# A change to a kernel

A Trainium2 kernel in raw Bass. Each change is traced through the code before it is run; then its result is given, and at the end why.

## The inputs

From the reference program:

~~~python
D_MODEL = 1024
BATCH = 1
SEQ = 512
DEPTH = 2
CHUNK = 64
EPS = 1e-6
D_RNN = 1536
RNN_BLOCKS = 16
BLOCK_W = D_RNN // RNN_BLOCKS
CONV_WIDTH = 4
LRU_C = 8.0
HEAD_DIM = 64
N_Q_HEADS = D_MODEL // HEAD_DIM
N_KV_HEADS = 2
GROUP = N_Q_HEADS // N_KV_HEADS
WINDOW = 128
WINDOW_CHUNKS = WINDOW // CHUNK
KEYS_PER_BLOCK = WINDOW_CHUNKS * CHUNK
NEG_INF = -1e30
D_FF = ((8 * D_MODEL // 3 + 255) // 256) * 256
kernel_name = "yoco_rglru_swa_sink_alibi_sandwich"
_drawn_inputs = setup_inputs
def setup_inputs(seed: int = 0) -> dict:
    key = jax.random.key(seed)
    ks = jax.random.split(key, 24)
    n_a = DEPTH // 2
    n_b = DEPTH - n_a
    f32 = jnp.float32
    nrm = lambda k, shape, fan: jax.random.normal(k, shape, f32) * fan ** -0.5
    gain = lambda k, shape: 1.0 + 0.05 * jax.random.normal(k, shape, f32)
    a0 = jax.random.uniform(ks[9], (n_a, D_RNN), f32, 0.9, 0.999)
    sig = a0 ** (1.0 / LRU_C)
    return {
        "x": jax.random.normal(ks[0], (BATCH, SEQ, D_MODEL), f32),
        "a_w_in": nrm(ks[1], (n_a, D_MODEL, 2 * D_RNN), D_MODEL),
        "a_conv_w": nrm(ks[2], (n_a, CONV_WIDTH, D_RNN), CONV_WIDTH),
        "a_conv_b": 0.01 * jax.random.normal(ks[3], (n_a, D_RNN), f32),
        "a_w_rg": nrm(ks[4], (n_a, RNN_BLOCKS, BLOCK_W, BLOCK_W), BLOCK_W),
        "a_b_rg": 0.01 * jax.random.normal(ks[5], (n_a, RNN_BLOCKS, BLOCK_W), f32),
        "a_w_ig": nrm(ks[6], (n_a, RNN_BLOCKS, BLOCK_W, BLOCK_W), BLOCK_W),
        "a_b_ig": 0.01 * jax.random.normal(ks[7], (n_a, RNN_BLOCKS, BLOCK_W), f32),
        "a_lam": jnp.log(sig / (1.0 - sig)),
        "a_w_out": nrm(ks[8], (n_a, D_RNN, D_MODEL), D_RNN),
        "kv_norm": gain(ks[10], (D_MODEL,)),
        "w_kv": nrm(ks[11], (D_MODEL, 2 * N_KV_HEADS * HEAD_DIM), D_MODEL),
        "b_w_q": nrm(ks[12], (n_b, D_MODEL, N_Q_HEADS * HEAD_DIM), D_MODEL),
        "b_sinks": jax.random.normal(ks[13], (n_b, N_Q_HEADS), f32),
        "b_w_o": nrm(ks[14], (n_b, N_Q_HEADS * HEAD_DIM, D_MODEL), N_Q_HEADS * HEAD_DIM),
        "ffn_w_gu": nrm(ks[15], (DEPTH, D_MODEL, 2 * D_FF), D_MODEL),
        "ffn_w_down": nrm(ks[16], (DEPTH, D_FF, D_MODEL), D_FF),
        "mix_pre": gain(ks[17], (DEPTH, D_MODEL)),
        "mix_post": gain(ks[18], (DEPTH, D_MODEL)),
        "ffn_pre": gain(ks[19], (DEPTH, D_MODEL)),
        "ffn_post": gain(ks[20], (DEPTH, D_MODEL)),
    }
def setup_inputs(seed=0):
    import zlib
    import numpy as np
    out = dict(_drawn_inputs(seed))
    spreads = {}
    factors = {'a_b_rg': 23.658, 'a_b_ig': 8.0}
    for name, (base, spread) in spreads.items():
        noise = np.random.default_rng([zlib.crc32(name.encode()), seed]).standard_normal(out[name].shape)
        drawn = base * np.exp(spread * noise) if base else spread * noise
        out[name] = __import__('jax').numpy.asarray(drawn.astype(out[name].dtype))
    for name, factor in factors.items():
        out[name] = (out[name] * factor).astype(out[name].dtype)
    return out
~~~

## The kernel

This version passes the check below. Parts that the changes do not touch are left out, as marked.

~~~python
import concourse.bass as bass
from concourse import mybir
from contextlib import ExitStack
F32 = mybir.dt.float32
F32R = mybir.dt.float32r
BF16 = mybir.dt.bfloat16
I32 = mybir.dt.int32
ALU = mybir.AluOpType
ACT = mybir.ActivationFunctionType
AX = mybir.AxisListType
P = 128
D, S, R, FF = 1024, 512, 1536, 2816
DC, RC, FC = D // P, R // P, FF // P
TC = S // P
BW = 96
HD, HEADS, CHUNK = 64, 16, 64
EPS = 1e-6
MASKED = 1e33
W_COLS = 1024
# ... lines 20 to 22 left out
T_DN = [T_GU[0] + 2 * FC, 0]
T_KV = T_DN[0] + FC
T_Q = T_KV + 2
T_O = T_Q + DC
T_GU[1] = T_O + DC
T_DN[1] = T_GU[1] + 2 * FC
T_END = T_DN[1] + FC
LAST_K = 4
RI_AT = [0, 256, 640 - 128]
RI_PAIRS = [[0, 1], [0, 1, 2], [1, 2]]
RI_COLS = 896
# ... lines 34 to 45 stand in the diff
    t -= 4
    while t >= 0 and is_gate_tile(t):
        t -= 4
    return t
def dmas_of(t):
    return 2 if T_Q <= t < T_GU[1] else 1
# ... lines 52 to 61 left out
        self.sem, self.n = sem, 0
# ... lines 63 to 66 left out
def trunk(nc, x, a_w_in, a_conv_w, a_conv_b, a_w_rg, a_b_rg, a_w_ig, a_b_ig, a_lam, a_w_out,
          kv_norm, w_kv, b_w_q, b_sinks, b_w_o, ffn_w_gu, ffn_w_down,
          mix_pre, mix_post, ffn_pre, ffn_post, out):
    at = {"top": (nc.sbuf_base + 63) // 64 * 64}
    def sb(name, shape, dt=F32, offset=None):
        n = 2 if dt == BF16 else 4
        for d in shape[1:]:
            n *= d
        if offset is None:
            offset = at["top"]
            at["top"] += (n + 31) // 32 * 32
        at[name] = offset
        return nc.alloc_sbuf_tensor_at(name, shape, dt, offset=offset)
# ... lines 80 to 82 left out
    raw = sb("raw", [P, 4, W_COLS])
    w_hi = sb("w_hi", [P, 4, W_COLS], F32R)
    w_lo = sb("w_lo", [P, 4, W_COLS], F32R)
# ... lines 86 to 90 left out
    ident = sb("ident", [P, P])
# ... lines 92 to 96 left out
    rnn = sb("rnn", [P, R_ROWS])
    half_b = sb("half_b", [P, 2 * RC])
# ... lines 99 to 105 stand in the diff
    U = at["top"]
    y_hi = sb("y_hi", [P, RC, S], F32R)
    y_lo = sb("y_lo", [P, RC, S], F32R)
    xc = sb("xc", [P, 3, S])
    xc_hi = sb("xc_hi", [P, 3, S], F32R)
    xc_lo = sb("xc_lo", [P, 3, S], F32R)
    t_u = sb("t_u", [P, 3, S])
    t_i = sb("t_i", [P, 3, S])
    e_u = sb("e_u", [P, 3, S])
    root01 = sb("root01", [P, 2, S])
    gate = sb("gate", [P, 3, S], F32, at["work"])
    root2 = sb("root2", [P, S], F32, at["work"] + 3 * S * 4)
# ... lines 118 to 125 stand in the diff
    hid_f = sb("hid_f", [P, FC, 2, S], F32, U)
    end_f = at["top"]
# ... lines 128 to 146 stand in the diff
    win_v = a_w_in[0].rearrange("(k p) (g m c) -> p k g m c", p=P, g=2, c=P)
    wout_v = a_w_out[0].rearrange("(k p) n -> k p n", p=P)
# ... lines 149 to 151 left out
    q_v = b_w_q[0].rearrange("(k p) (g m d) -> p k g m d", p=P, g=2, d=HD)
    o_v = b_w_o[0].rearrange("(g m d) n -> g m d n", g=2, d=HD)
# ... lines 154 to 158 left out
    last_tile = [T_OUT + RC - 1, T_DN[0] + FC - 1, T_O + DC - 1, T_DN[1] + FC - 1]
    with ExitStack() as ctx:
        ps = ctx.enter_context(nc.psum_tensor("ps", [P, 8, S], F32))
        def bank(b):
            return ps[:, b, :]
        def acc(t):
# ... lines 165 to 171 stand in the diff
        gain_landed = sem("gain_landed")
        post_landed = sem("post_landed")
# ... lines 174 to 182 left out
        params_ready = sem("params_ready")
# ... lines 184 to 189 left out
        w_hi_ready = sem("w_hi_ready")
        w_lo_ready = sem("w_lo_ready")
        tiles_done = sem("tiles_done")
        acc_ready = sem("acc_ready")
# ... lines 194 to 213 left out
        silu_ready = sem("silu_ready")
        hid_ready = sem("hid_ready")
# ... lines 216 to 222 stand in the diff
        v_ready = sem("v_ready")
        q_read = sem("q_read")
        qhi_ready = sem("qhi_ready")
        qlo_ready = sem("qlo_ready")
        s_ready = sem("s_ready")
        s_read = sem("s_read")
        max_ready = sem("max_ready")
        p_exp = sem("p_exp")
        den_ready = sem("den_ready")
        p0_ready = sem("p0_ready")
        p1_ready = sem("p1_ready")
        pt_ready = sem("pt_ready")
        phi_ready = sem("phi_ready")
        plo_ready = sem("plo_ready")
        o_ready = sem("o_ready")
        ohi_ready = sem("ohi_ready")
        olo_ready = sem("olo_ready")
# ... lines 240 to 245 left out
        def _(sp):
            def raw_free(t):
                if raw_before(t) >= 0:
                    sp.wait_ge(w_lo_ready, raw_before(t) + 1)
            def chunks(t, src):
                raw_free(t)
                dst = raw[:, t % 4, :].rearrange("p (k n) -> p k n", n=P)
                sp.dma_start(dst, src).then_inc(raw_landed[t % 4], 16)
            def rows(t, src):
                raw_free(t)
                sp.dma_start(raw[:, t % 4, :], src).then_inc(raw_landed[t % 4], 16)
            def load_in(t):
                g, p = t // 8, t % 8
                half, m = (1, 3 * g + p) if p < 3 else (0, 3 * g + p - 3)
                chunks(t, win_v[:, :, half, m, :])
            def load_gates(t):
# ... lines 262 to 264 left out
                else:
                    sp.wait_ge(w_lo_ready, t - 8 + 1)
                for b, r0, n, k, p0 in ri_parts:
                    lo = RI_AT[k] + BW * b
                    sp.dma_start(ri_raw[p0:p0 + n, which, lo:lo + BW], rg_v[which][r0:r0 + n, b, g, :])\
                        .then_inc(ri_landed[which], 16)
            def load_gains(b):
                if b == 0:
                    sp.wait_ge(w_lo_ready, T_OUT)
# ... lines 274 to 313 left out
            for m in range(DC):
                t = T_O + m
                raw_free(t)
                for g in range(2):
                    sp.dma_start(raw[HD * g:HD * g + HD, t % 4, :], o_v[g, m, :, :]).then_inc(raw_landed[t % 4], 16)
# ... lines 319 to 326 left out
        def _(pool):
            steps = Count(pool_steps)
            def then(ins):
                pool.wait_ge(pool_steps, steps.inc(ins))
            nc.gpsimd.memset(eps[:, :], EPS)
            nc.gpsimd.memset(ones_row[:, :], 1.0)
            then(nc.gpsimd.memset(ident[:, :], 0.0))
            nc.gpsimd.affine_select(out=ident[:, :], in_=ident[:, :], compare_op=ALU.not_equal, fill=1.0, base=0,
                                    pattern=[[-1, P]], channel_multiplier=1).then_inc(ident_ready, 1)
# ... lines 336 to 342 stand in the diff
                pool.wait_ge(gelu_ready, c + 1)
                pool.wait_ge(state_ready, c + 1)
                nc.gpsimd.tensor_tensor(t_i[:, j, :], t_i[:, j, :], gate[:, j, :], ALU.mult).then_inc(y_ready, 1)
                pool.wait_ge(yhi_ready, c + 1)
                nc.gpsimd.tensor_tensor(y_lo[:, c, :], t_i[:, j, :], y_hi[:, c, :].bitcast(F32), ALU.subtract)\
                    .then_inc(ylo_ready, 1)
            def scale_rows(t):
                pool.wait_ge(raw_landed[t % 4], raw_count(t))
                col = R_KV if t < T_Q else R_Q
# ... lines 352 to 372 stand in the diff
                if t >= T_END:
                    return
                if is_gate_tile(t):
                    which = t % 8 - R_TILE
                    act.wait_ge(ri_landed[which], 96 * (t // 8 + 1))
                elif T_KV <= t < T_O:
                    act.wait_ge(raw_scaled, scaled_index(t) + 1)
                else:
                    act.wait_ge(raw_landed[t % 4], raw_count(t))
                if t >= 4:
                    act.wait_ge(tiles_done, t - 3)
                if is_gate_tile(t):
                    nc.scalar.copy(w_hi[:, t % 4, 0:RI_COLS], ri_raw[:, t % 8 - R_TILE, :]).then_inc(w_hi_ready, 1)
                else:
                    nc.scalar.copy(w_hi[:, t % 4, :], raw[:, t % 4, :]).then_inc(w_hi_ready, 1)
# ... lines 388 to 392 left out
            def x_high(b, t):
                act.wait_ge(turned, TC * (b + 1) + t + 1)
                nc.scalar.copy(x_hi[:, :, t * P:(t + 1) * P], turned_in(t)).then_inc(xhi_ready, 1)
# ... lines 396 to 419 left out
            nc.scalar.activation(sp_t[:, 1, :], sp_t[:, 0, :], ACT.Exp, scale=-1.0).then_inc(lam_exp, 1)
            def tanh_i(g):
                for j in range(3):
                    c = 3 * g + j
                    act.wait_ge(tiles_done, 8 * g + I_TILE + 1)
# ... lines 425 to 498 left out
            def post(b, t):
                act.wait_ge(acc_ready, TC * b + t + 1)
# ... lines 501 to 524 left out
            def ffn(f):
                def silu(n):
                    act.wait_ge(tiles_done, T_GU[f] + 2 * n + 1)
                    nc.scalar.activation(hid_f[:, n, 1, :], bank(2 * n % 8), ACT.Silu).then_inc(silu_ready, 1)
                def hid_high(n):
                    act.wait_ge(hid_ready, FC * f + n + 1)
                    nc.scalar.copy(hid[:, n, 0, :], hid_f[:, n, 1, :]).then_inc(hidhi_ready, 1)
# ... lines 532 to 537 left out
                for k in range(FC - LAST_K):
                    split_hi(T_DN[f] + k + 3)
                    if k == 0:
                        hid_high(FC - 1)
# ... lines 542 to 603 stand in the diff
            for t in range(TC):
                post(3, t)
        @block.vector
        def _(dve):
            v = nc.vector
            steps = Count(dve_steps)
            def then(ins):
                dve.wait_ge(dve_steps, steps.inc(ins))
            def split_lo(t):
                if t >= T_END:
                    return
                dve.wait_ge(w_hi_ready, t + 1)
                if is_gate_tile(t):
                    v.tensor_tensor(w_lo[:, t % 4, 0:RI_COLS], ri_raw[:, t % 8 - R_TILE, :],
                                    w_hi[:, t % 4, 0:RI_COLS].bitcast(F32), ALU.subtract).then_inc(w_lo_ready, 1)
                else:
                    v.tensor_tensor(w_lo[:, t % 4, :], raw[:, t % 4, :], w_hi[:, t % 4, :].bitcast(F32), ALU.subtract)\
                        .then_inc(w_lo_ready, 1)
# ... lines 622 to 630 left out
            def normalise_x(t):
# ... lines 632 to 636 left out
                v.scalar_tensor_tensor(out=work[:, t % 2, :], in0=h[:, t, :], scalar=r, in1=acc(3), op0=ALU.mult,
                                       op1=ALU.mult).then_inc(hn_ready, 1)
# ... lines 639 to 650 left out
            v.tensor_copy(rnn[:, :], ps[:, 3, 0:R_ROWS]).then_inc(rnn_ready, 1)
# ... lines 652 to 657 left out
            def parameters():
# ... lines 659 to 665 left out
                for n in (11, 9, 7, 5, 3, 1):
                    then(v.tensor_tensor(sp_t[:, 0, :], sp_t[:, 0, :], sp_t[:, 2, :], ALU.mult))
                    then(v.tensor_scalar(sp_t[:, 0, :], sp_t[:, 0, :], 1.0 / n, None, ALU.add))
                then(v.tensor_tensor(sp_t[:, 0, :], sp_t[:, 0, :], sp_t[:, 1, :], ALU.mult))
                then(v.tensor_scalar(sp_t[:, 0, :], sp_t[:, 0, :], 2.0, None, ALU.mult))
                then(v.tensor_tensor(sp_t[:, 0, :], sp_t[:, 0, :], sp_t[:, 3, :], ALU.add))
                v.tensor_scalar(sp2[:, :], sp_t[:, 0, :], 2.0, None, ALU.mult)
                v.tensor_scalar(sp4[:, :], sp_t[:, 0, :], -4.0, None, ALU.mult)
                dve.wait_ge(params_landed, 16 * 8)
# ... lines 675 to 685 stand in the diff
                    v.scalar_tensor_tensor(out=t_i[:, j, :], in0=t_i[:, j, :], scalar=1.0, in1=xc[:, j, :],
                                           op0=ALU.add, op1=ALU.mult).then_inc(gated_xc, 1)
            def recurrence(g, j):
                c = 3 * g + j
                dve.wait_ge(roots_ready, c + 1)
                v.scalar_tensor_tensor(out=t_u[:, j, :], in0=e_u[:, j, :], scalar=1.0, in1=t_u[:, j, :],
                                       op0=ALU.add, op1=ALU.mult)
# ... lines 693 to 698 left out
            def conv(g, j):
                c = 3 * g + j
                src = bank((12 * g + j) % 8)
                dve.wait_ge(tiles_done, 8 * g + j + 1)
# ... lines 703 to 707 left out
                for back in (1, 2, 3):
                    tap = R_CONV_W + RC * (3 - back) + c
                    ins = v.scalar_tensor_tensor(out=xc[:, j, back:], in0=src[:, 0:S - back], scalar=rnn[:, tap:tap + 1],
# ... lines 711 to 757 left out
            def after_pre(b, t):
# ... lines 759 to 761 left out
                if b == 1:
                    v.tensor_scalar(work[:, 1, :], h[:, t, :], r, None, ALU.mult).then_inc(hn_ready, 1)
# ... lines 764 to 766 left out
                v.scalar_tensor_tensor(out=work[:, 1, :], in0=h[:, t, :], scalar=r, in1=gpre[:, :], op0=ALU.mult,
                                       op1=ALU.mult).then_inc(hn_ready, 1)
# ... lines 769 to 788 left out
            def ffn(f):
                def gated(n):
                    dve.wait_ge(tiles_done, T_GU[f] + 2 * n + 2)
# ... lines 792 to 804 left out
                for k in range(FC - LAST_K):
                    split_lo(T_DN[f] + k + 3)
                    if k == 0:
                        gated(FC - 1)
                    if k == 1:
# ... lines 810 to 900 stand in the diff
            for t in range(TC):
                after_post(3, t)
        @block.tensor
        def _(pe):
            def products(out_ps, hi_w, lo_w, hi_x, lo_x, first, final):
                nc.tensor.matmul(out_ps, hi_w, hi_x, start=first, stop=False)
                nc.tensor.matmul(out_ps, hi_w, lo_x, start=False, stop=False)
                return nc.tensor.matmul(out_ps, lo_w, hi_x, start=False, stop=final)
            def tile_ready(t):
                pe.wait_ge(w_lo_ready, t + 1)
# ... lines 911 to 916 left out
            def rows(t, tok, hi, lo, first, final):
                for half in range(2):
                    n = slice(half * S, half * S + S)
                    nc.tensor.matmul(bank(2 * tok + half), hi, w_hi[:, t % 4, n], start=first, stop=False)
                    nc.tensor.matmul(bank(2 * tok + half), hi, w_lo[:, t % 4, n], start=False, stop=False)
                for half in range(2):
                    n = slice(half * S, half * S + S)
                    ins = nc.tensor.matmul(bank(2 * tok + half), lo, w_hi[:, t % 4, n], start=False, stop=final)
                return ins
# ... lines 926 to 930 left out
            def token_half(b, i, first_tile, half):
# ... lines 932 to 934 left out
                pe.wait_ge(xlo_ready, TC * (b + 1) + 2 * half + 2)
                ins = columns(t, i, tok=slice(half * S // 2, (half + 1) * S // 2))
                if half == 1:
                    ins.then_inc(tiles_done, 1)
            def down(b, first_tile, n_tiles, hi, lo, order, bank_free, k_ready):
                for k in range(n_tiles - LAST_K):
                    tile_ready(first_tile + k)
                    k_ready(k)
                    for t in order:
                        if k == 0:
                            bank_free(t)
                        tok = slice(t * P, (t + 1) * P)
                        ins = rows(first_tile + k, t, hi(k)[:, tok], lo(k)[:, tok], k == 0, False)
                    ins.then_inc(tiles_done, 1)
            def drain(b, t, ks, first_tile, n_tiles, hi, lo, k_ready):
                tok = slice(t * P, (t + 1) * P)
                for k in ks:
# ... lines 952 to 955 left out
                    if t == TC - 1:
                        ins.then_inc(tiles_done, 1)
# ... lines 958 to 1005 left out
            def gate_bank_free(n, g):
# ... lines 1007 to 1012 left out
                before, j = (n - 8) // 12, (n - 8) % 12
                sem_of = [conv_ready, gelu_ready, tr_ready, ti_ready][j // 3]
                pe.wait_ge(sem_of, 3 * before + j % 3 + 1)
            def block_gates(g, which):
# ... lines 1017 to 1020 left out
                for m in range(3):
                    n = 12 * g + 6 + 3 * which + m
                    gate_bank_free(n, g)
                    ks = RI_PAIRS[m]
# ... lines 1025 to 1028 left out
                ins.then_inc(tiles_done, 1)
            for g in range(4):
                for p in range(6):
# ... lines 1032 to 1035 left out
                    columns(8 * g + p, (12 * g + p) % 8).then_inc(tiles_done, 1)
# ... lines 1037 to 1050 left out
            def ffn(f):
                token_half(2 * f, 3, T_GU[f], 1)
                for n in range(2, FC):
                    if n >= 4:
                        pe.wait_ge(hid_ready, FC * f + n - 3)
                    for u in range(2):
                        t = T_GU[f] + 2 * n + u
                        tile_ready(t)
                        columns(t, 2 * n % 8 + u).then_inc(tiles_done, 1)
# ... lines 1060 to 1062 left out
                def hid_ready_for(k):
                    pe.wait_ge(hidlo_ready, FC * f + k + 1)
                args = (T_DN[f], FC, lambda k: hid[:, k, 0, :], lambda k: hid[:, k, 1, :])
# ... lines 1066 to 1152 stand in the diff
        "w_kv", "b_w_q", "b_sinks", "b_w_o", "ffn_w_gu", "ffn_w_down", "mix_pre", "mix_post", "ffn_pre", "ffn_post"]
def kernel(**inputs):
# ... lines 1155 to 1167 left out
~~~

## The check

Each version is built for the chip and then run in the instruction-level simulator with its race detector on. The run must end, and the outputs must be finite and agree with the reference within bounds. A version can fail by a data race, a semaphore race, a deadlock, NaN or inf, wrong values, a read of memory that it has not written, or a refusal by the build. The simulator fills memory that was never written with NaN and refuses most reads of bytes that still belong to an earlier tile.

## Change 1, to the kernel above

~~~diff
--- before.py
+++ after.py
@@ -34,12 +34,9 @@
 R_TILE, I_TILE = 6, 7
 R_CONV_W, R_CONV_B, R_BRG, R_BIG, R_LAM, R_KV, R_Q, R_ROWS = 0, 48, 60, 72, 84, 96, 104, 112
 PAIRS_H = HEADS // 2
-STEPS = range(-1, PAIRS_H + 2)
-Q_BANK = [2, 3, 4, 5, 5, 5, 5, 5]
-Q_PARTS = [range(0, 2), range(2, 4), range(4, 6), range(6, 8)]
-def o_half(m, j):
-    pair, half = (m - 2, 1) if j == 1 else (m - 1, 0) if j == 3 else (-1, 0)
-    return (pair, half) if 0 <= pair < PAIRS_H else None
+WIN = 3 * CHUNK
+STEPS = range(-1, PAIRS_H)
+Q_BANK = [2, 3] + [2] * 6
 def is_gate_tile(t):
     return t < T_OUT and t % 8 >= R_TILE
 def raw_before(t):
@@ -99,7 +96,7 @@
     sp2 = sb("sp2", [P, RC])
     sp4 = sb("sp4", [P, RC])
     sp_t = sb("sp_t", [P, 4, RC])
-    dist = sb("dist", [P, 3 * CHUNK])
+    dist = sb("dist", [P, 3, WIN])
     slopes = sb("slopes", [P, HEADS])
     sinks_in = sb("sinks_in", [P, HEADS])
     sinks = sb("sinks", [P, DC, TC, 2])
@@ -118,8 +115,8 @@
     root = [root01[:, 0, :], root01[:, 1, :], root2[:, :]]
     end_a = at["top"]
     r_rows = sb("r_rows", [P, P], F32, at["e_u"])
-    dist_i = sb("dist_i", [P, 3 * CHUNK], I32, at["e_u"] + 4 * P)
-    dist_n = sb("dist_n", [P, 3 * CHUNK], F32, at["e_u"] + 8 * P)
+    dist_i = sb("dist_i", [P, WIN], I32, at["e_u"] + 4 * P)
+    dist_n = sb("dist_n", [P, WIN], F32, at["e_u"] + 8 * P)
     gain_row = sb("gain_row", [1, D], F32, at["y_lo"])
     at["top"] = U
     hid = sb("hid", [P, FC, 2, S], F32R)
@@ -128,19 +125,17 @@
     at["top"] = U
     o_hi = sb("o_hi", [P, DC, S], F32R)
     o_lo = sb("o_lo", [P, DC, S], F32R)
-    q = sb("q", [P, 2, S])
     q_hi = sb("q_hi", [P, 2, S], F32R)
     q_lo = sb("q_lo", [P, 2, S], F32R)
-    v_sb = sb("v_sb", [P, S])
-    k_hi = sb("k_hi", [P, S], F32R)
-    k_lo = sb("k_lo", [P, S], F32R)
-    v_hi = sb("v_hi", [P, TC, P], F32R)
-    v_lo = sb("v_lo", [P, TC, P], F32R)
-    va_hi = sb("va_hi", [P, TC, P], F32R)
-    va_lo = sb("va_lo", [P, TC, P], F32R)
-    s_sb = sb("s_sb", [P, 2, TC, 2, 3 * CHUNK])
-    p_hi = sb("p_hi", [P, 2, 4 * P], F32R)
-    p_lo = sb("p_lo", [P, 2, 4 * P], F32R)
+    k_hi = sb("k_hi", [P, CHUNK + S], F32R)
+    k_lo = sb("k_lo", [P, CHUNK + S], F32R)
+    k_pad = [sb(f"k_pad{i}", [P, CHUNK], F32, at[name]) for i, name in enumerate(("k_hi", "k_lo"))]
+    v_diag = sb("v_diag", [P, 2 * TC, 2, CHUNK])
+    v_hi = sb("v_hi", [P, 2 * TC, P], F32R)
+    v_lo = sb("v_lo", [P, 2 * TC, P], F32R)
+    s_sb = sb("s_sb", [P, 2, TC, 3, 2, CHUNK])
+    p_hi = sb("p_hi", [P, 2, TC, P], F32R)
+    p_lo = sb("p_lo", [P, 2, TC, P], F32R)
     sm = sb("sm", [P, 2, 6, 2 * TC])
     end_b = at["top"]
     assert max(end_a, end_f, end_b) <= nc.sbuf_usable_end, (end_a, end_f, end_b, nc.sbuf_usable_end)
@@ -165,7 +160,8 @@
             return ps[:, 2 * t:2 * t + 2, :].rearrange("p b n -> p (b n)")
         def turned_in(t):
             return ps[:, 2 * t:2 * t + 2, :].rearrange("p b (k n) -> p (b k) n", n=P)
-        o_ps = ps[:, 6:8, :].rearrange("p b (j g n) -> p (b j) g n", g=2, n=P)
+        def turned_v(half):
+            return bank(half).rearrange("p (c n) -> p c n", n=P)
         def sem(name):
             return ctx.enter_context(nc.semaphore(name))
         x_landed = [sem(f"x_landed{c}") for c in range(TC)]
@@ -216,7 +212,9 @@
         hidhi_ready = sem("hidhi_ready")
         hidlo_ready = sem("hidlo_ready")
         dve_steps = sem("dve_steps")
-        v_read = sem("v_read")
+        kpad_ready = sem("kpad_ready")
+        klo_ready = sem("klo_ready")
+        vdiag_ready = sem("vdiag_ready")
         khi_ready = sem("khi_ready")
         v_turned = sem("v_turned")
         vhi_ready = sem("vhi_ready")
@@ -336,7 +334,7 @@
             nc.gpsimd.memset(ri_raw[:, :, :], 0.0).then_inc(zero_ready, 1)
             for n in range(HEADS):
                 nc.gpsimd.memset(slopes[:, n:n + 1], -(2.0 ** (-8.0 * (n + 1) / HEADS)))
-            nc.gpsimd.iota(dist_i[:, :], pattern=[[-1, 3 * CHUNK]], base=CHUNK, channel_multiplier=1)\
+            nc.gpsimd.iota(dist_i[:, :], pattern=[[-1, WIN]], base=CHUNK, channel_multiplier=1)\
                 .then_inc(consts_ready, 1)
             for c in range(RC):
                 j = c % 3
@@ -352,21 +350,26 @@
                 tile = raw[:, t % 4, :].rearrange("p (k n) -> p k n", n=P)
                 gains = rnn[:, col:col + DC].rearrange("p (k o) -> p k o", o=1).broadcast_to([P, DC, P])
                 nc.gpsimd.tensor_tensor(tile, tile, gains, ALU.mult).then_inc(raw_scaled, 1)
-            for t in range(T_KV, T_Q + 4):
+            def split_lo(t):
+                pool.wait_ge(w_hi_ready, t + 1)
+                nc.gpsimd.tensor_tensor(w_lo[:, t % 4, :], raw[:, t % 4, :], w_hi[:, t % 4, :].bitcast(F32),
+                                        ALU.subtract).then_inc(w_lo_ready, 1)
+            for t in range(T_KV, T_Q + 2):
                 scale_rows(t)
-            for m in STEPS:
-                if 2 <= m + 2 < PAIRS_H:
-                    pool.wait_ge(qhi_ready, m + 3)
-                    nc.gpsimd.tensor_tensor(q_lo[:, m % 2, :], q[:, m % 2, :], q_hi[:, m % 2, :].bitcast(F32),
-                                            ALU.subtract).then_inc(qlo_ready, 1)
-                if m + 4 < PAIRS_H + 3:
-                    t = T_Q + m + 4
-                    pool.wait_ge(w_lo_ready, t)
-                    pool.wait_ge(w_hi_ready, t + 1)
-                    nc.gpsimd.tensor_tensor(w_lo[:, t % 4, :], raw[:, t % 4, :], w_hi[:, t % 4, :].bitcast(F32),
-                                            ALU.subtract).then_inc(w_lo_ready, 1)
-                if m + 5 < PAIRS_H:
-                    scale_rows(T_Q + m + 5)
+            pool.wait_ge(acc_ready, 2 * TC)
+            nc.gpsimd.memset(v_diag[:, :, :, :], 0.0)
+            nc.gpsimd.memset(k_pad[0][:, :], 0.0)
+            nc.gpsimd.memset(k_pad[1][:, :], 0.0).then_inc(kpad_ready, 1)
+            scale_rows(T_Q + 2)
+            scale_rows(T_Q + 3)
+            pool.wait_ge(w_lo_ready, T_Q + 2)
+            split_lo(T_Q + 2)
+            split_lo(T_Q + 3)
+            scale_rows(T_Q + 4)
+            for t in range(T_Q + 4, T_O + 4):
+                split_lo(t)
+                if t + 1 < T_O:
+                    scale_rows(t + 1)
         @block.scalar
         def _(act):
             def split_hi(t):
@@ -542,62 +545,66 @@
             ffn(0)
             boundary(1)
             act.wait_ge(tiles_done, T_KV + 1)
-            nc.scalar.copy(k_hi[:, :], bank(0)).then_inc(khi_ready, 1)
+            act.wait_ge(kpad_ready, 1)
+            nc.scalar.mul(k_hi[:, CHUNK:], bank(0), HD ** -0.5).then_inc(khi_ready, 1)
             split_hi(T_Q + 2)
-            act.wait_ge(v_turned, 1)
-            nc.scalar.copy(v_hi[:, :, :], bank(6).rearrange("p (j n) -> p j n", n=P)).then_inc(vhi_ready, 1)
-            nc.scalar.copy(va_hi[0:HD, 1:TC, :], ps[0:HD, 7, P:S].rearrange("p (j n) -> p j n", n=P))\
-                .then_inc(vhi_ready, 1)
             def q_high(m):
-                act.wait_ge(q_read, m + 1)
-                nc.scalar.copy(q_hi[:, m % 2, :], q[:, m % 2, :]).then_inc(qhi_ready, 1)
+                act.wait_ge(tiles_done, T_Q + m + 1)
+                if m >= 2:
+                    act.wait_ge(s_ready, 2 * (m - 2) + 2)
+                nc.scalar.copy(q_hi[:, m % 2, :], bank(Q_BANK[m])).then_inc(qhi_ready, 1)
+            q_high(0)
+            split_hi(T_Q + 3)
+            for half in range(2):
+                act.wait_ge(v_turned, half + 1)
+                nc.scalar.copy(v_hi[:, 4 * half:4 * half + 4, :], turned_v(half)).then_inc(vhi_ready, 1)
+            q_high(1)
             def exponentials(m, js):
                 if js[0] == 0:
                     act.wait_ge(max_ready, m + 1)
                 for j in js:
-                    c0 = CHUNK if j == 0 else 0
                     for g in range(2):
                         n = 2 * j + g
-                        nc.scalar.activation(s_sb[:, m % 2, j, g, c0:], s_sb[:, m % 2, j, g, c0:], ACT.Exp,
+                        nc.scalar.activation(s_sb[:, m % 2, j, :, g, :], s_sb[:, m % 2, j, :, g, :], ACT.Exp,
                                              bias=sm[:, m % 2, 1, n:n + 1], accum_out=sm[:, m % 2, 3, n:n + 1])
                 if js[-1] == TC - 1:
                     nc.scalar.activation(sm[:, m % 2, 4, :], sm[:, m % 2, 2, :], ACT.Exp).then_inc(p_exp, 1)
-            def p_high(n):
-                act.wait_ge(pt_ready, n + 1)
-                if n % TC > 0:
-                    nc.scalar.copy(p_hi[0:HD, n % 2, 2 * P:], ps[0:HD, 2 + n % 2, 2 * P:])
-                nc.scalar.copy(p_hi[:, n % 2, 0:2 * P], ps[:, 2 + n % 2, 0:2 * P]).then_inc(phi_ready, 1)
-            def o_high(m, half):
-                act.wait_ge(o_ready, 2 * m + half + 1)
-                js = slice(2 * half, 2 * half + 2)
-                for g in range(2):
-                    rows = slice(HD * g, HD * g + HD)
-                    ins = nc.scalar.copy(o_hi[rows, m, :].rearrange("p (j n) -> p j n", n=P)[:, js, :],
-                                         o_ps[rows, js, g, :])
-                ins.then_inc(ohi_ready, 1)
-            q_high(0)
-            q_high(1)
+            def divided(m):
+                act.wait_ge(den_ready, m + 1)
+                for j in range(TC):
+                    n = 2 * j + 1
+                    ins = nc.scalar.mul(s_sb[:, m % 2, j, :, 1, :], s_sb[:, m % 2, j, :, 1, :], sm[:, m % 2, 5, n:n + 1])
+                ins.then_inc(p1_ready, 1)
+            def p_high(m, odd):
+                act.wait_ge(pt_ready, 2 * m + odd + 1)
+                n = 4 * P - odd * CHUNK
+                nc.scalar.copy(p_hi[:, odd, :, :].rearrange("p c n -> p (c n)")[:, 0:n], ps[:, odd, 0:n])\
+                    .then_inc(phi_ready, 1)
+            def o_high(m):
+                act.wait_ge(o_ready, m + 1)
+                nc.scalar.copy(o_hi[:, m, :], bank(3)).then_inc(ohi_ready, 1)
             for m in STEPS:
-                for j in range(TC):
-                    if 0 <= TC * m + j - 4 < TC * PAIRS_H:
-                        p_high(TC * m + j - 4)
-                    if j == 0 and 2 <= m + 2 < PAIRS_H:
-                        q_high(m + 2)
-                    if j == 0 and m + 4 < PAIRS_H + 3:
-                        split_hi(T_Q + m + 4)
-                    if j in (1, 2) and 0 <= m < PAIRS_H:
-                        exponentials(m, range(2 * j - 2, 2 * j))
-                    if j == 3 and 0 <= m < PAIRS_H:
-                        act.wait_ge(den_ready, m + 1)
-                        for n in range(TC):
-                            c0 = CHUNK if n == 0 else 0
-                            ins = nc.scalar.mul(s_sb[:, m % 2, n, 1, c0:], s_sb[:, m % 2, n, 1, c0:],
-                                                sm[:, m % 2, 5, 2 * n + 1:2 * n + 2])
-                        ins.then_inc(p1_ready, 1)
-                    if o_half(m, j):
-                        o_high(*o_half(m, j))
-            for k in range(DC - LAST_K):
-                split_hi(T_O + k + 3)
+                if m >= 1:
+                    o_high(m - 1)
+                if m >= 0:
+                    divided(m)
+                if m + 5 <= 9:
+                    split_hi(T_Q + m + 5)
+                if m == 5:
+                    split_hi(T_O + 2)
+                    split_hi(T_O + 3)
+                if m >= 0:
+                    p_high(m, 0)
+                    p_high(m, 1)
+                if m + 1 < PAIRS_H:
+                    exponentials(m + 1, [0, 1])
+                if m + 3 < PAIRS_H:
+                    q_high(m + 3)
+                if m + 1 < PAIRS_H:
+                    exponentials(m + 1, [2, 3])
+            o_high(PAIRS_H - 1)
+            for t in range(T_O + 4, T_O + DC - 1):
+                split_hi(t)
             boundary(2)
             ffn(1)
             split_hi(T_END - 1)
@@ -675,11 +682,14 @@
                 for j in range(TC):
                     v.tensor_copy(sinks[:, :, j, :], sinks_in[:, :].rearrange("p (g m) -> p m g", g=2))
                 dve.wait_ge(consts_ready, 1)
-                then(v.tensor_copy(dist[:, :], dist_i[:, :]))
-                then(v.tensor_scalar(dist_n[:, :], dist[:, :], -1.0, None, ALU.mult))
-                then(v.tensor_tensor(dist[:, :], dist[:, :], dist_n[:, :], ALU.max))
-                v.memset(dist[0:CHUNK, 2 * CHUNK:3 * CHUNK], MASKED)
-                v.memset(dist[CHUNK:P, 0:CHUNK], MASKED).then_inc(params_ready, 1)
+                then(v.tensor_copy(dist[:, 1, :], dist_i[:, :]))
+                then(v.tensor_scalar(dist_n[:, :], dist[:, 1, :], -1.0, None, ALU.mult))
+                then(v.tensor_tensor(dist[:, 1, :], dist[:, 1, :], dist_n[:, :], ALU.max))
+                v.memset(dist[0:CHUNK, 1, 2 * CHUNK:], MASKED)
+                then(v.memset(dist[CHUNK:P, 1, 0:CHUNK], MASKED))
+                v.tensor_copy(dist[:, 0, :], dist[:, 1, :])
+                then(v.tensor_copy(dist[:, 2, :], dist[:, 1, :]))
+                v.memset(dist[:, 0, 0:CHUNK], MASKED).then_inc(params_ready, 1)
             def with_gate(g):
                 for j in range(3):
                     dve.wait_ge(ti_ready, 3 * g + j + 1)
@@ -810,91 +820,81 @@
                         hid_low(FC - 1)
             ffn(0)
             boundary(1)
+            dve.wait_ge(khi_ready, 1)
+            v.scalar_tensor_tensor(out=k_lo[:, CHUNK:], in0=bank(0), scalar=HD ** -0.5, in1=k_hi[:, CHUNK:].bitcast(F32),
+                                   op0=ALU.mult, op1=ALU.subtract).then_inc(klo_ready, 1)
             dve.wait_ge(tiles_done, T_KV + 2)
-            v.tensor_copy(v_sb[:, :], bank(1)).then_inc(v_read, 1)
-            dve.wait_ge(khi_ready, 1)
-            v.tensor_tensor(k_lo[:, :], bank(0), k_hi[:, :].bitcast(F32), ALU.subtract)
-            split_lo(T_Q + 2)
-            def q_in(m):
-                dve.wait_ge(tiles_done, T_Q + m + 1)
-                v.tensor_scalar(q[:, m % 2, :], bank(Q_BANK[m]), HD ** -0.5, None, ALU.mult).then_inc(q_read, 1)
+            for g in range(2):
+                head = slice(HD * g, HD * g + HD)
+                ins = v.tensor_copy(v_diag[head, :, g, :], ps[head, 1, :].rearrange("p (c n) -> p c n", n=CHUNK))
+            ins.then_inc(vdiag_ready, 1)
             def q_low(m):
                 dve.wait_ge(qhi_ready, m + 1)
-                v.tensor_tensor(q_lo[:, m % 2, :], q[:, m % 2, :], q_hi[:, m % 2, :].bitcast(F32), ALU.subtract)\
+                v.tensor_tensor(q_lo[:, m % 2, :], bank(Q_BANK[m]), q_hi[:, m % 2, :].bitcast(F32), ALU.subtract)\
                     .then_inc(qlo_ready, 1)
-            dve.wait_ge(vhi_ready, 2)
-            v.tensor_tensor(v_lo[:, :, :], bank(6).rearrange("p (j n) -> p j n", n=P), v_hi[:, :, :].bitcast(F32),
-                            ALU.subtract)
-            v.tensor_tensor(va_lo[0:HD, 1:TC, :], ps[0:HD, 7, P:S].rearrange("p (j n) -> p j n", n=P),
-                            va_hi[0:HD, 1:TC, :].bitcast(F32), ALU.subtract).then_inc(v_ready, 1)
-            for b in range(2):
-                then(v.memset(s_sb[:, b, 0, :, 0:CHUNK], -1e30))
-            def biased(m, j):
-                dve.wait_ge(s_ready, TC * m + j + 1)
-                c0 = CHUNK if j == 0 else 0
+            q_low(0)
+            for half in range(2):
+                dve.wait_ge(vhi_ready, half + 1)
+                v.tensor_tensor(v_lo[:, 4 * half:4 * half + 4, :], turned_v(half),
+                                v_hi[:, 4 * half:4 * half + 4, :].bitcast(F32), ALU.subtract).then_inc(v_ready, 1)
+            q_low(1)
+            def biased(m, pair):
+                dve.wait_ge(s_ready, 2 * m + pair + 1)
+                js = slice(2 * pair, 2 * pair + 2)
                 for g in range(2):
                     head = m + PAIRS_H * g
-                    ins = v.scalar_tensor_tensor(out=s_sb[:, m % 2, j, g, c0:], in0=dist[:, c0:],
-                                                 scalar=slopes[:, head:head + 1], in1=ps[:, g, c0:3 * CHUNK],
+                    src = ps[:, 4 + 2 * pair + g, 0:2 * WIN].rearrange("p (c w) -> p c w", w=CHUNK)
+                    into = s_sb[:, m % 2, js, :, :, :].rearrange("p j c g w -> p (j c) g w")[:, :, g, :]
+                    away = dist[:, pair:pair + 2, :].rearrange("p j (c w) -> p (j c) w", w=CHUNK)
+                    ins = v.scalar_tensor_tensor(out=into, in0=away, scalar=slopes[:, head:head + 1], in1=src,
                                                  op0=ALU.mult, op1=ALU.add)
                 ins.then_inc(s_read, 1)
             def row_max(m):
                 b = m % 2
-                dve.wait_ge(s_read, TC * (m + 1))
-                then(v.tensor_reduce(sm[:, b, 0, :], s_sb[:, b, :, :, :].rearrange("p j g w -> p (j g) w"), AX.X, ALU.max))
+                dve.wait_ge(s_read, 2 * (m + 1))
+                then(v.tensor_reduce(sm[:, b, 0, :].rearrange("p (j g) -> p j g", g=2),
+                                     s_sb[:, b, :, :, :, :].rearrange("p j c g w -> p j g c w"), AX.XY, ALU.max))
                 sink = sinks[:, m, :, :].rearrange("p j g -> p (j g)")
                 then(v.tensor_tensor(sm[:, b, 0, :], sm[:, b, 0, :], sink, ALU.max))
                 v.tensor_scalar(sm[:, b, 1, :], sm[:, b, 0, :], -1.0, None, ALU.mult)
                 v.tensor_tensor(sm[:, b, 2, :], sink, sm[:, b, 0, :], ALU.subtract).then_inc(max_ready, 1)
-            def normalise(m):
+            def divided(m):
                 b = m % 2
                 dve.wait_ge(p_exp, m + 1)
                 then(v.tensor_tensor(sm[:, b, 5, :], sm[:, b, 3, :], sm[:, b, 4, :], ALU.add))
                 v.reciprocal(sm[:, b, 5, :], sm[:, b, 5, :]).then_inc(den_ready, 1)
                 dve.wait_ge(den_ready, m + 1)
-                for n in range(TC):
-                    c0 = CHUNK if n == 0 else 0
-                    ins = v.tensor_scalar(s_sb[:, b, n, 0, c0:], s_sb[:, b, n, 0, c0:], sm[:, b, 5, 2 * n:2 * n + 1],
-                                          None, ALU.mult)
+                for j in range(TC):
+                    ins = v.tensor_scalar(s_sb[:, b, j, :, 0, :], s_sb[:, b, j, :, 0, :], sm[:, b, 5, 2 * j:2 * j + 1], None,
+                                          ALU.mult)
                 ins.then_inc(p0_ready, 1)
-            def p_low(n):
-                dve.wait_ge(phi_ready, n + 1)
-                b = 2 + n % 2
-                if n % TC > 0:
-                    v.tensor_tensor(p_lo[0:HD, n % 2, 2 * P:], ps[0:HD, b, 2 * P:], p_hi[0:HD, n % 2, 2 * P:].bitcast(F32),
-                                    ALU.subtract)
-                v.tensor_tensor(p_lo[:, n % 2, 0:2 * P], ps[:, b, 0:2 * P], p_hi[:, n % 2, 0:2 * P].bitcast(F32),
-                                ALU.subtract).then_inc(plo_ready, 1)
-            def o_low(m, half):
-                dve.wait_ge(ohi_ready, 2 * m + half + 1)
-                js = slice(2 * half, 2 * half + 2)
-                for g in range(2):
-                    rows = slice(HD * g, HD * g + HD)
-                    lo = o_lo[rows, m, :].rearrange("p (j n) -> p j n", n=P)[:, js, :]
-                    hi = o_hi[rows, m, :].rearrange("p (j n) -> p j n", n=P)[:, js, :]
-                    ins = v.tensor_tensor(lo, o_ps[rows, js, g, :], hi.bitcast(F32), ALU.subtract)
-                ins.then_inc(olo_ready, 1)
-            q_in(0)
-            q_in(1)
-            q_low(0)
-            q_low(1)
+            def p_low(m, odd):
+                dve.wait_ge(phi_ready, 2 * m + odd + 1)
+                n = 4 * P - odd * CHUNK
+                v.tensor_tensor(p_lo[:, odd, :, :].rearrange("p c n -> p (c n)")[:, 0:n], ps[:, odd, 0:n],
+                                p_hi[:, odd, :, :].rearrange("p c n -> p (c n)")[:, 0:n].bitcast(F32), ALU.subtract)\
+                    .then_inc(plo_ready, 1)
+            def o_low(m):
+                dve.wait_ge(ohi_ready, m + 1)
+                v.tensor_tensor(o_lo[:, m, :], bank(3), o_hi[:, m, :].bitcast(F32), ALU.subtract).then_inc(olo_ready, 1)
             for m in STEPS:
-                for j in range(TC):
-                    if j == 0 and 2 <= m + 2 < PAIRS_H:
-                        q_in(m + 2)
-                    if j == 3 and 0 <= m < PAIRS_H:
-                        normalise(m)
-                    if m + 1 < PAIRS_H:
-                        biased(m + 1, j)
-                    if 0 <= TC * m + j - 4 < TC * PAIRS_H:
-                        p_low(TC * m + j - 4)
-                    if j == 0 and 0 <= m < PAIRS_H:
-                        row_max(m)
-                    if o_half(m, j):
-                        o_low(*o_half(m, j))
-            dve.wait_ge(w_lo_ready, T_O + 3)
-            for k in range(DC - LAST_K):
-                split_lo(T_O + k + 3)
+                if m >= 0:
+                    divided(m)
+                if m >= 1:
+                    o_low(m - 1)
+                if m + 1 < PAIRS_H:
+                    biased(m + 1, 0)
+                    biased(m + 1, 1)
+                    row_max(m + 1)
+                if m >= 0:
+                    p_low(m, 0)
+                    p_low(m, 1)
+                if m + 3 < PAIRS_H:
+                    q_low(m + 3)
+            o_low(PAIRS_H - 1)
+            dve.wait_ge(w_lo_ready, T_O + 4)
+            for t in range(T_O + 4, T_O + DC - 1):
+                split_lo(t)
             boundary(2)
             ffn(1)
             split_lo(T_END - 1)
@@ -1066,87 +1066,105 @@
                 down(2 * f + 1, *args, [2, 3, 0, 1], gu_bank_free, hid_ready_for)
                 boundary(2 * f + 1, *args, hid_ready_for)
             ffn(0)
-            pe.wait_ge(v_read, 1)
-            for j in range(TC):
-                ins = nc.tensor.transpose(ps[:, 6, j * P:(j + 1) * P], v_sb[:, j * P:(j + 1) * P], ident[:, :])
-            for j in range(1, TC):
-                ins = nc.tensor.transpose(ps[0:HD, 7, j * P:(j + 1) * P], v_sb[:, j * P - HD:j * P], ident[:, :])
-            ins.then_inc(v_turned, 1)
+            pe.wait_ge(vdiag_ready, 1)
+            pe.wait_ge(klo_ready, 1)
+            for half in range(2):
+                for c in range(4):
+                    src = v_diag[:, 4 * half + c, :, :].rearrange("p g n -> p (g n)")
+                    ins = nc.tensor.transpose(turned_v(half)[:, c, :], src, ident[:, :])
+                ins.then_inc(v_turned, 1)
             token_half(1, 3, T_KV, 1)
-            def q_chunk(m, ks):
+            def scores(m):
+                pe.wait_ge(qlo_ready, m + 1)
+                if m > 0:
+                    pe.wait_ge(s_read, 2 * m)
+                for pair in range(2):
+                    for j in (2 * pair, 2 * pair + 1):
+                        qs, keys = slice(j * P, (j + 1) * P), slice(j * P, j * P + WIN)
+                        for n, (a, k) in enumerate(((q_hi, k_hi), (q_hi, k_lo), (q_lo, k_hi))):
+                            for g in range(2):
+                                head = slice(HD * g, HD * g + HD)
+                                into = ps[:, 4 + 2 * pair + g, (j % 2) * WIN:(j % 2) * WIN + WIN]
+                                ins = nc.tensor.matmul(into, a[head, m % 2, qs], k[head, keys], start=n == 0, stop=n == 2)
+                    ins.then_inc(s_ready, 1)
+            def queries(m, ks):
                 if ks[0] == 0:
                     tile_ready(T_Q + m)
-                    if m >= 4:
-                        pe.wait_ge(q_read, m)
+                    pe.wait_ge(qlo_ready, 1 if m == 2 else m)
                 ins = columns(T_Q + m, Q_BANK[m], ks)
                 if ks[-1] == DC - 1:
                     ins.then_inc(tiles_done, 1)
-            def scores(m, j):
-                if j == 0:
-                    pe.wait_ge(qlo_ready, m + 1)
-                if m > 0 or j > 0:
-                    pe.wait_ge(s_read, TC * m + j)
-                c0 = CHUNK if j == 0 else 0
-                keys = slice(j * P - CHUNK + c0, j * P + P)
-                for g in range(2):
-                    head = slice(HD * g, HD * g + HD)
-                    qs = slice(j * P, (j + 1) * P)
-                    ins = products(ps[:, g, c0:3 * CHUNK], q_hi[head, m % 2, qs], q_lo[head, m % 2, qs],
-                                   k_hi[head, keys], k_lo[head, keys], True, True)
-                ins.then_inc(s_ready, 1)
-            def turn_p(n):
-                m, j, b = n // TC, n % TC, n // TC % 2
-                if j == 0:
-                    pe.wait_ge(p0_ready, m + 1)
-                    pe.wait_ge(p1_ready, m + 1)
-                if n >= 2:
-                    pe.wait_ge(plo_ready, n - 1)
-                into = bank(2 + n % 2)
-                for g in range(2):
-                    ins = nc.tensor.transpose(into[:, g * P:(g + 1) * P], s_sb[:, b, j, g, CHUNK:3 * CHUNK], ident[:, :])
-                if j > 0:
-                    for g in range(2):
-                        ins = nc.tensor.transpose(into[0:HD, (2 + g) * P:(3 + g) * P], s_sb[:, b, j, g, 0:CHUNK],
-                                                  ident[:, :])
+            def turn_p(m):
+                b = m % 2
+                pe.wait_ge(p0_ready, m + 1)
+                pe.wait_ge(p1_ready, m + 1)
+                if m > 0:
+                    pe.wait_ge(plo_ready, 2 * m)
+                else:
+                    pe.wait_ge(v_ready, 2)
+                def turn_part(c, rows, j, part):
+                    n = rows.stop - rows.start
+                    col = (c // 2) * P + (CHUNK if n == CHUNK and rows.start == 0 else 0)
+                    src = s_sb[rows, b, j, part, :, :].rearrange("p g w -> p (g w)")
+                    return nc.tensor.transpose(ps[:, c % 2, col:col + n], src, ident[rows, rows])
+                for j in range(TC):
+                    ins = turn_part(2 * j, slice(0, P), j, 1)
                 ins.then_inc(pt_ready, 1)
-            def values(n):
-                m, j = n // TC, n % TC
-                pe.wait_ge(plo_ready, n + 1)
-                if m > 0 and j % 2 == 0:
-                    pe.wait_ge(olo_ready, 2 * m - 1 + j // 2)
-                o = o_ps[:, j, :, :].rearrange("p g n -> p (g n)")
-                both, before = slice(0, 2 * P), slice(2 * P, 4 * P)
-                ins = products(o, v_hi[:, j, :], v_lo[:, j, :], p_hi[:, n % 2, both], p_lo[:, n % 2, both], True, j == 0)
-                if j > 0:
-                    ins = products(o, va_hi[0:HD, j, :], va_lo[0:HD, j, :], p_hi[0:HD, n % 2, before],
-                                   p_lo[0:HD, n % 2, before], False, True)
-                if j % 2:
-                    ins.then_inc(o_ready, 1)
-            q_chunk(2, range(DC))
-            pe.wait_ge(v_ready, 1)
+                for j in range(TC):
+                    if j > 0:
+                        turn_part(2 * j - 1, slice(0, CHUNK), j, 0)
+                    ins = turn_part(2 * j + 1, slice(CHUNK, P), j, 2)
+                ins.then_inc(pt_ready, 1)
+            def values(m):
+                if m > 0:
+                    pe.wait_ge(olo_ready, m)
+                for odd in range(2):
+                    pe.wait_ge(plo_ready, 2 * m + odd + 1)
+                    for i in range(TC):
+                        c = 2 * i + odd
+                        n = min(P, S - c * CHUNK)
+                        into = ps[:, 3, c * CHUNK:c * CHUNK + n]
+                        nc.tensor.matmul(into, v_hi[:, c, :], p_hi[:, odd, i, 0:n], start=not odd, stop=False,
+                                         skip_group_check=True)
+                        nc.tensor.matmul(into, v_hi[:, c, :], p_lo[:, odd, i, 0:n], start=False, stop=False,
+                                         skip_group_check=True)
+                        ins = nc.tensor.matmul(into, v_lo[:, c, :], p_hi[:, odd, i, 0:n], start=False, stop=bool(odd),
+                                               skip_group_check=True)
+                ins.then_inc(o_ready, 1)
+            def o_rows(k, t):
+                tok = slice(t * P, (t + 1) * P)
+                return rows(T_O + k, t, o_hi[:, k, tok], o_lo[:, k, tok], k == 0, False)
             for m in STEPS:
-                for j in range(TC):
-                    if 0 <= TC * m + j - 4 < TC * PAIRS_H:
-                        turn_p(TC * m + j - 4)
-                    if m + 1 < PAIRS_H:
-                        scores(m + 1, j)
-                    if 3 <= m + 3 < PAIRS_H:
-                        q_chunk(m + 3, Q_PARTS[j])
-                    if 0 <= TC * m + j - 5 < TC * PAIRS_H:
-                        values(TC * m + j - 5)
-            def attention_bank_free(t):
-                if t == 0:
-                    pe.wait_ge(s_read, TC * PAIRS_H)
-                elif t == 2:
-                    pe.wait_ge(q_read, PAIRS_H)
-                elif t == 1:
-                    pe.wait_ge(plo_ready, TC * PAIRS_H)
-                else:
-                    pe.wait_ge(olo_ready, 2 * PAIRS_H)
+                if m + 1 < PAIRS_H:
+                    scores(m + 1)
+                if m + 3 < PAIRS_H:
+                    queries(m + 3, range(0, 5))
+                    if m < 0:
+                        queries(m + 3, range(5, DC))
+                if m >= 0:
+                    turn_p(m)
+                    if m + 3 < PAIRS_H:
+                        queries(m + 3, range(5, DC))
+                    if m == PAIRS_H - 2:
+                        tile_ready(T_O + 3)
+                        pe.wait_ge(s_read, 2 * PAIRS_H)
+                        pe.wait_ge(olo_ready, 4)
+                        for k in range(DC - LAST_K):
+                            o_rows(k, 2)
+                    values(m)
+                    if m == PAIRS_H - 2:
+                        for k in range(DC - LAST_K):
+                            o_rows(k, 3)
             def o_ready_for(k):
-                pe.wait_ge(olo_ready, 2 * k + 2)
+                pe.wait_ge(olo_ready, k + 1)
             o_args = (T_O, DC, lambda k: o_hi[:, k, :], lambda k: o_lo[:, k, :])
-            down(2, *o_args, [0, 2, 1, 3], attention_bank_free, o_ready_for)
+            for k in range(0, DC - LAST_K, 2):
+                o_rows(k, 0)
+                o_rows(k + 1, 0)
+                if k == 0:
+                    o_ready_for(DC - 1)
+                o_rows(k, 1).then_inc(tiles_done, 1)
+                o_rows(k + 1, 1).then_inc(tiles_done, 1)
             boundary(2, *o_args, o_ready_for)
             ffn(1)
 _INS = ["x", "a_w_in", "a_conv_w", "a_conv_b", "a_w_rg", "a_b_rg", "a_w_ig", "a_b_ig", "a_lam", "a_w_out", "kv_norm",
~~~

### Trace

1. Hunks in order.
- Constants: `o_half` and `Q_PARTS` go, `WIN = 192`, `STEPS` is -1..7, `Q_BANK = [2, 3, 2, ...]`.
- SBUF: `dist` grows to [P, 3, 192]. `q`, `v_sb`, `va_hi` and `va_lo` go. `k_hi` and `k_lo` get 64 pad columns, with F32 aliases `k_pad`. `v_diag` is new, and `s_sb` becomes (slot, j, part, g, w).
- Semaphores: `kpad_ready`, `klo_ready` and `vdiag_ready` replace `v_read`.
- Pool: memsets of `v_diag` and the pads, then `split_lo` for T_Q+2..T_O+3.
- Scalar: K is scaled, q is copied straight from PSUM, and one `o_high` runs per pair.
- Vector: `dist` built in three forms, `biased` by pair of blocks, `row_max` over XY.
- Tensor: V transposes into banks 0 and 1, scores in 4..7, queries in 2, P transposes in 0 and 1, values in 3, and output rows issued early.

2. Space. After U, the attention phase is 32768 (o) + 8192 (q) + 4608 (k) + 4096 (`v_diag`) + 8192 (v) + 12288 (`s_sb`) + 8192 (p) + 384 (`sm`) = 78720 bytes. `hid` alone takes 90112. The printed phase-a buffers also make 49152 + 36864 + 4096 = 90112. Only `dist` adds to the total: 1536 bytes below U. Several allocations below U are left out, so the total cannot be formed; some risk remains.

3. Who writes the pads before PE reads them? Pool waits `acc_ready` 8, when the last FFN products on `hid` are done, then memsets `v_diag` and both pads; the last increments `kpad_ready`. Each Q7 core takes Pool instructions in order, so that completion covers the earlier memsets. Scalar waits `kpad_ready`, Vector waits `khi_ready`, PE waits `klo_ready`. The last key slice, j=3, is 384:576 and ends exactly at CHUNK + S.

4. Is the scaling right? `k_hi` is the rounding of bank0/8, `k_lo` is bank0/8 - `k_hi`, and q is unscaled. The product is scaled once.

5. Mask. `dist[:, 0, 0:64]` is MASKED, and pair 0 uses forms 0 and 1 while pair 1 uses 1 and 2. The source is 384 columns as [6, 64]; `into` merges (j c) at stride 128, since 3*128 = 384. Shapes agree, and only one input is in PSUM. All of `s_sb` is written before `row_max`. Its input has four free dims, which the 4-D operand layout holds.

6. Weight tiles. Scalar issues T_Q+4..T_O+1 at m=-1..4 and T_O+2, T_O+3 at m=5. T_O+3 needs `tiles_done` T_O, and query 7 finishes in PE step 4. Pool follows in order, and Vector resumes at T_O+4 after `w_lo_ready` T_O+4. `scale_rows` covers T_Q+2..T_O-1 once each. The two engines' `w_lo_ready` increments are kept apart by `pool.wait_ge(w_lo_ready, T_Q + 2)`.

7. Bank handoffs.
- Bank 0/1: V transposes wait `klo_ready` and `vdiag_ready`. `turn_p(0)` waits `v_ready` 2, and later trips wait `plo_ready` 2m.
- Bank 2: query 2 waits `qlo_ready` 1, query m waits m.
- Bank 3: `values(0)` follows `scores(1)`, which waited `qlo_ready` 2; later trips wait `olo_ready` m.
- Banks 4..7: the first scores follow `token_half(1, 3, T_KV, 1)`, whose wait is `xlo_ready` 12. The early output rows wait `s_read` 16.

8. Is there a cycle? In step 0, PE needs `qlo_ready` 3 for query 3. That comes from `q_low(2)` at the end of Vector step -1, fed by `q_high(2)` after `exponentials(0, [0, 1])`, which needs only `max_ready` 1. In step 6 PE waits `s_read` 16; Vector reaches `biased(7, 1)` after `o_low(5)`, and `values(5)` is already issued. Step 7 needs nothing later. No cycle appears. Slot reuse of `s_sb` by `biased(m+1)` follows `p_low(m-1, 1)`, thus both turns of m-1.

9. P transposes. Even c=2j: 128 queries at column 128j of bank 0. Odd c=2j+1: block j's rows 64:128 at 128j, block j+1's rows 0:64 at 128j+64. The last column used is 448, matching `n = 4 * P - odd * CHUNK`. The addressing holds. Another question arises: for j=1, `turn_part(1, slice(0, 64), ...)` and `turn_part(3, slice(64, 128), ...)` run back to back, from different row tiles, into the same quadrants of bank 1. The Trainium skill's PSUM page says that such writes can collide, and nothing waits between them. Transposes in this form are not named as measured, so this is a possible conflict.

10. Values, the only place where partial sums overlap in one bank. For odd=0 the loop runs i=0..3 with `into` = columns 0:128, 128:256, 256:384, 384:512 of bank 3, and `start=not odd` is True on the first matmul of each i. By "PSUM — Partial Sum Buffer", such a first matmul clears the written bits of the whole 2 KiB bank in the written quadrants, leaving the data. Do the even groups damage each other? No: each finishes its three products before the next start. The bits are another matter. After i=1 starts, columns 0:128 are clear; after i=3, only 384:512 remain set.

11. Now odd=1, with `start=False`. i=0 is c=1, columns 64:192. All those bits are clear, so `v_hi @ p_hi` overwrites the sums from chunks 0 and 2 and sets the bits; the next two products add. c=3 covers 192:320, clear: overwritten. c=5 covers 320:448: 320:384 overwritten, 384:448 added. c=7 covers 448:512: added. Thus columns 64:384 lose their even-chunk contribution, roughly half of the attention output for five of eight chunks, in every pair. The values stay finite. `skip_group_check=True` turns off the group check on exactly these matmuls, so it raises no complaint. No later line adds the lost part: `o_high` copies bank 3 as it stands.

12. Output rows. `o_rows(k, 2)` for k=0..3 waits `olo_ready` 4, and `o_rows(k, 3)` comes after it. Rows 0 follow `values(7)`, which waited `plo_ready` 16; rows 1 wait `olo_ready` 8. Four `tiles_done` increments replace the four of `down`. These bank starts each own a full bank, so bits are safe there.

13. Weighing. Certain on every schedule by the bank-wide clear: lost partial sums in `values`, giving finite wrong outputs. Merely possible: a row-tile conflict in `turn_p`, or space for `dist`. The forecast is wrong values, with residual doubt over how widely the simulator applies the clear.

Verdict before the run: it gives wrong values (chance of passing: 24 in 100).

### Result

The version read memory that it had not written, or went out of bounds.

~~~text
RuntimeError: Attempt to read data for sbuf tensor k_hi_96 (id: 53) accessed memory that's potentially conflicting with
  - k_pad0_98 (line 76, 
~~~

## Trying a fix

The message, cut after `(line 76,`, refuses a read of `k_hi` because some bytes belong to `k_pad0`; line 76 is likely the allocation in `sb`. The new `k_pad` line places two F32 tensors at the offsets of `k_hi` and `k_lo`. Pool zeroes columns 0:64 through them, while Scalar and Vector write only `[:, CHUNK:]`. Block 0 in `scores` then reads columns 0:192. Step 3 checked order, not ownership. The pads need writes through `k_hi` and `k_lo` themselves: a separate zero buffer, rounded by the engines that already write those F32R tensors, supplies them, and `k_pad1` gets the same cure. The fault found in steps 10 and 11 lies behind this one; its `start` flag is mended too, so that only the first group clears bank 3.

~~~diff
--- before.py
+++ after.py
@@ -130,5 +130,5 @@
     k_hi = sb("k_hi", [P, CHUNK + S], F32R)
     k_lo = sb("k_lo", [P, CHUNK + S], F32R)
-    k_pad = [sb(f"k_pad{i}", [P, CHUNK], F32, at[name]) for i, name in enumerate(("k_hi", "k_lo"))]
+    k_pad = sb("k_pad", [P, CHUNK])
     v_diag = sb("v_diag", [P, 2 * TC, 2, CHUNK])
     v_hi = sb("v_hi", [P, 2 * TC, P], F32R)
@@ -359,6 +359,5 @@
             pool.wait_ge(acc_ready, 2 * TC)
             nc.gpsimd.memset(v_diag[:, :, :, :], 0.0)
-            nc.gpsimd.memset(k_pad[0][:, :], 0.0)
-            nc.gpsimd.memset(k_pad[1][:, :], 0.0).then_inc(kpad_ready, 1)
+            nc.gpsimd.memset(k_pad[:, :], 0.0).then_inc(kpad_ready, 1)
             scale_rows(T_Q + 2)
             scale_rows(T_Q + 3)
@@ -547,4 +546,5 @@
             act.wait_ge(tiles_done, T_KV + 1)
             act.wait_ge(kpad_ready, 1)
+            nc.scalar.copy(k_hi[:, 0:CHUNK], k_pad[:, :])
             nc.scalar.mul(k_hi[:, CHUNK:], bank(0), HD ** -0.5).then_inc(khi_ready, 1)
             split_hi(T_Q + 2)
@@ -822,4 +822,5 @@
             boundary(1)
             dve.wait_ge(khi_ready, 1)
+            v.tensor_tensor(k_lo[:, 0:CHUNK], k_pad[:, :], k_hi[:, 0:CHUNK].bitcast(F32), ALU.subtract)
             v.scalar_tensor_tensor(out=k_lo[:, CHUNK:], in0=bank(0), scalar=HD ** -0.5, in1=k_hi[:, CHUNK:].bitcast(F32),
                                    op0=ALU.mult, op1=ALU.subtract).then_inc(klo_ready, 1)
@@ -1125,5 +1126,5 @@
                         n = min(P, S - c * CHUNK)
                         into = ps[:, 3, c * CHUNK:c * CHUNK + n]
-                        nc.tensor.matmul(into, v_hi[:, c, :], p_hi[:, odd, i, 0:n], start=not odd, stop=False,
+                        nc.tensor.matmul(into, v_hi[:, c, :], p_hi[:, odd, i, 0:n], start=not odd and i == 0, stop=False,
                                          skip_group_check=True)
                         nc.tensor.matmul(into, v_hi[:, c, :], p_lo[:, odd, i, 0:n], start=False, stop=False,
~~~

Every byte of both key tensors is now written under its own name, before `khi_ready` or `klo_ready`. The zero buffer adds 256 bytes to the attention phase: 78976 against 90112 for `hid`. In `values`, one bank-wide clear precedes four even groups that overwrite clear columns, and the odd groups then add. Doubt remains over a simulator clear narrower than the bank, and over the row tiles of `turn_p`; a pass is somewhat likelier than not. Chance of passing: 66 in 100.

The patched version failed with a data race.

~~~text
PsumBankConflict: PSUM bank conflict (core 0): PE WRITE(ps) and the earlier PE WRITE(ps) both use PSUM bank 1, partitions 0-31, and nothing orders them: the earlier instruction is PE instruction #3175 and engine PE is only synchronized with PE instructions through #3131. PSUM collision: two Tensor Engine matmuls from different row tiles (stationary operands at SBUF partitions 64 and 0, tiling mode 64x128) write the same PSUM bank quadrant (partitions 0-127 and 0-127) without ordering. The PE array runs different row tiles of one tiling mode concurrently; on trn2 this is NRT error 1004 (PSUM_COLLISION) at 4 or more fp32 columns per matmul and silently wrong sums at 1-2 columns. Order the two with a semaphore wait, or put them on different banks. (neuron-cc's scheduler fences such pairs, in a pass concourse does not run; Tile serializes the accesses to each PSUM bank.)
[cut]
~~~

### A second try, on top of the first

The first fault is gone: the run passes the `k_hi` read and reaches `turn_p`. Whether the `start` change was needed is not shown yet. The new message confirms the conflict that step 9 held possible. In bank 1, the odd loop issues part 2 of block 0 from rows 64:128, then part 0 of block 1 from rows 0:64, and goes on alternating. Each writes all 128 partitions, at disjoint columns, and only queue order lies between them; disjoint columns do not help within one bank quadrant. A repair must keep the two row tiles apart. Issuing the four part-2 turns first, then waiting once for their completion before the three part-0 turns, needs one semaphore and no new bank. In `scores`, heads already use separate banks.

~~~diff
--- before.py
+++ after.py
@@ -231,4 +231,5 @@
         p1_ready = sem("p1_ready")
         pt_ready = sem("pt_ready")
+        p_half_turned = sem("p_half_turned")
         phi_ready = sem("phi_ready")
         plo_ready = sem("plo_ready")
@@ -1113,7 +1114,9 @@
                 ins.then_inc(pt_ready, 1)
                 for j in range(TC):
-                    if j > 0:
-                        turn_part(2 * j - 1, slice(0, CHUNK), j, 0)
                     ins = turn_part(2 * j + 1, slice(CHUNK, P), j, 2)
+                ins.then_inc(p_half_turned, 1)
+                pe.wait_ge(p_half_turned, m + 1)
+                for j in range(1, TC):
+                    ins = turn_part(2 * j - 1, slice(0, CHUNK), j, 0)
                 ins.then_inc(pt_ready, 1)
             def values(m):
~~~

Inside a pair the wait orders rows 64:128 before rows 0:64. Across pairs, `plo_ready` 2m follows the final `pt_ready` of the pair before, so the next part-2 turns are ordered too. The matmuls complete in order, so one increment covers four turns, and the count rises by one per pair without a cycle. The semaphore total is only partly printed. Left over are the bank-3 sums and any later fault in the output rows. Chance of passing: 72 in 100.

The patched version passed the check.

The check passes with both patches, and the second run's message is gone; the patched version was not run on a chip. The two row tiles in bank 1 are now ordered, which cures that conflict; the pads hold the same zeros as before, under their own names. No run tested the `start` hunk alone. Given up is any overlap between the part-2 and part-0 turns inside a pair.

## Why change 1 failed

The refusal rests on the check's statement about bytes of an earlier tensor and on the message. Before the change no pad was needed: `c0 = CHUNK` for j=0 kept the key slice inside written columns. For this fault only the checker objects, since the address and the zeros are the same in both forms and `kpad_ready`, `khi_ready` and `klo_ready` order them before the read.

The second fault is the conflict of step 9. The rule comes from the Trainium skill's PSUM page, and the simulator applies it to these transposes: two TensorE writes from different row tiles of one tiling mode may not meet in one bank and quadrant, and TensorE's queue order does not separate them. Before the change each transpose of P read all 128 partitions of `s_sb`, so there was one row tile and no such pair.

The trace in hindsight. Step 3 is right on order but incomplete: it closed on time order through `kpad_ready`, although step 1 had noted "F32 aliases `k_pad`". The stated check, the `at[name]` offset and the absence of any write to `k_hi[:, 0:CHUNK]` showed the refusal. `scores(0)` precedes `values(0)` in PE order, so it comes ahead of the fault forecast in step 13, which lists the refusal nowhere and so forecast the wrong result.

Step 9 found the row-tile conflict, but steps 9 and 13 rated it as merely possible. The code settles it: the two turns share bank 1 and all its quadrants, and no wait lies between them. It also precedes `values(0)`, so it was the next fault to show.

Steps 10 and 11 name a third fault that the PSUM page supports: `start=not odd` clears the bank four times, and columns 64:384 lose the even groups' sums. No run shows its result. The patched version lacks it, through `start=not odd and i == 0`. The space sums in step 2 recount correctly.

To carry over. When a change lays a second tensor over part of another to initialise it, check for every read that those bytes were written under the name being read; semaphore order alone does not satisfy this checker. When the stationary operands of matmuls or transposes start at different partitions, check that no two row tiles of one tiling mode write one PSUM bank quadrant without a wait or an explicit drain between them.
